# A change to a kernel

A Trainium2 kernel in raw Bass. Each change is traced through the code before it is run; then its result is given, and at the end why.

## The inputs

From the reference program:

~~~python
D_MODEL = 1024
BATCH = 1
SEQ = 512
DEPTH = 2
DEEPNORM_ALPHA = (2 * DEPTH) ** 0.25
DEEPNORM_BETA = (8 * DEPTH) ** -0.25
LN_EPS = 1e-5
ROPE_THETA = 500000.0
ROPE_FRACTION = 4
RWKV_HEAD_DIM = 64
RWKV_DIM = D_MODEL // 2
RWKV_HEADS = RWKV_DIM // RWKV_HEAD_DIM
DECAY_LORA = max(32, int(round(1.8 * D_MODEL ** 0.5 / 32)) * 32)
ICLR_LORA = max(32, int(round(1.8 * D_MODEL ** 0.5 / 32)) * 32)
GATE_LORA = max(32, int(round(0.6 * D_MODEL ** 0.8 / 32)) * 32)
RWKV_GN_EPS = 64e-5
RWKV_PROJ_COLS = 3 * RWKV_DIM + DECAY_LORA + ICLR_LORA + GATE_LORA
MOBA_HEAD_DIM = 128
MOBA_WIDTH = D_MODEL - RWKV_DIM
MOBA_HEADS = MOBA_WIDTH // MOBA_HEAD_DIM
MOBA_BLOCK = 256
MOBA_TOPK = 3
MOBA_Q_CHUNK = 16
AB_IN_COLS = RWKV_PROJ_COLS + 3 * MOBA_WIDTH
AB_OUT_COLS = RWKV_DIM + MOBA_WIDTH
DIL_PAIRS = ((128, 1), (512, 4), (2048, 16))
DIL_GROUPS = len(DIL_PAIRS)
DIL_HEAD_DIM = 128
DIL_HEADS = D_MODEL // DIL_HEAD_DIM
C_WIDTH = DIL_HEADS * DIL_HEAD_DIM
def setup_inputs(seed=0):
    out = dict(first_inputs(seed))
    for name, value in second_inputs(seed + 1).items():
        if name != "x":
            out[name + "_2"] = value
    return out
def setup_inputs(seed=0):
    import zlib
    import numpy as np
    out = dict(_drawn_inputs(seed))
    spreads = {}
    factors = {'ab_w_up': 8.0,
     'ab_a0': 6.435,
     'ab_k_k': 156.455,
     'ab_k_a': 8.0,
     'ab_lnx_g': 8.0,
     'ab_lnx_b': 8.0,
     's5_lambda_re_2': 200.0,
     'mix_gain_2': 3.59,
     'ln_mix_post_2': 3.131,
     'ln_ffn_pre_2': 3.376,
     'ln_ffn_post_2': 48.163,
     's5_lambda_im_2': 24.221,
     's5_b_re_2': 33.704,
     's5_b_im_2': 34.184,
     's5_c_re_2': 34.68,
     's5_c_im_2': 33.864,
     's5_log_dt_2': 24.345}
    for name, (base, spread) in spreads.items():
        noise = np.random.default_rng([zlib.crc32(name.encode()), seed]).standard_normal(out[name].shape)
        drawn = base * np.exp(spread * noise) if base else spread * noise
        out[name] = jnp.asarray(drawn.astype(out[name].dtype))
    for name, factor in factors.items():
        out[name] = (out[name] * factor).astype(out[name].dtype)
    return out
~~~

## The kernel

This version passes the check below. Parts that the changes do not touch are left out, as marked.

~~~python
from collections import namedtuple
from contextlib import ExitStack
import numpy as np
import concourse.bass as bass
from concourse import mybir
F32 = mybir.dt.float32
F32R = mybir.dt.float32r
BF16 = mybir.dt.bfloat16
ALU = mybir.AluOpType
ACT = mybir.ActivationFunctionType
AX = mybir.AxisListType
P = 128
# ... lines 13 to 42 left out
PARAM_COLS = {"mix": 15, "w0": 4, "a0": 4, "kk": 4, "ka": 4, "rk": 4, "gng": 4, "gnb": 4,
# ... lines 44 to 52 left out
TILE = 4 * T
# ... lines 54 to 98 left out
class Core:
# ... lines 100 to 140 left out
    def param(self, name, j=None):
        a, b = PARAM_AT[name]
        return self.params[:, a:b] if j is None else self.params[:, a + j:a + j + 1]
# ... lines 144 to 160 left out
    def __init__(self, core, name, at=None, end=None):
        core.stage += 1
        self.core, self.nc, self.tag = core, core.nc, f"{name}{core.stage}_"
# ... lines 164 to 188 left out
        self.cleared, self.core.to_clear = self.core.to_clear, []
# ... lines 190 to 201 left out
def done(eng, ins, sem):
    ins.then_inc(sem, 1)
    COUNTS[sem.name] = COUNTS.get(sem.name, 0) + 1
# ... lines 205 to 208 left out
    done(act, act.activation(out, out, ACT.Exp, scale=-0.5), sem)
# ... lines 210 to 219 left out
class Plain(Evac):
    def __init__(self, Z, off=0):
        self.Z, self.off = Z, off
    def act(self, act, core, b, i):
        act.activation(self.Z[:, b + self.off, :], core.bank(i), ACT.Copy).then_inc(core.freed(i), 1)
class Scaled(Evac):
    def __init__(self, Z, off, rms, scale=1.0):
        self.Z, self.off, self.rms, self.scale = Z, off, rms, scale
# ... lines 228 to 246 left out
    def __init__(self, hh, hl, n, before=None):
        self.hh, self.hl, self.before = hh, hl, before
# ... lines 249 to 271 left out
class Gated(Evac):
# ... lines 273 to 275 left out
    def setup(self, st, tag):
        line = st.core.line
        self.gate, self.up, self.prod, self.sg = (line[i] for i in (SQ0, SQ1, SUM, SSUM))
        self.s = st.sems("sig both prod hidden_hi hidden_lo", tag)
    def act(self, act, core, b, i):
# ... lines 281 to 284 left out
        act.activation(self.sg[:], self.gate[:], ACT.Sigmoid).then_inc(self.s.sig, 1)
        act.wait_ge(self.s.prod, n)
        act.activation(self.hh[:, n - 1, :], self.prod[:], ACT.Copy).then_inc(self.s.hidden_hi, 1)
    def dve(self, dve, core, b, i):
# ... lines 289 to 294 left out
        dve.tensor_tensor(self.gate[:], core.bank(i - 1), inv, ALU.mult).then_inc(core.freed(i - 1), 1)
# ... lines 296 to 298 left out
        dve.tensor_tensor(self.up[:], self.up[:], self.gate[:], ALU.mult).then_inc(self.s.both, 1)
# ... lines 300 to 307 left out
class Shift(Evac):
# ... lines 309 to 315 left out
    def act(self, act, core, b, i):
# ... lines 317 to 320 left out
        act.activation(self.tmp[b % 2][:, 1:T + 1], core.bank(i), ACT.Copy).then_inc(core.freed(i), 1)
    def dve(self, dve, core, b, i):
# ... lines 323 to 334 left out
        dve.scalar_tensor_tensor(self.Z[:, z, :], diff[:], core.param("mix", z), tmp[:, 1:T + 1], ALU.mult, ALU.add).then_inc(self.s.mixed, 1)
SWAP = list(range(16, 32)) + list(range(16))
class MobaTiles(Evac):
# ... lines 338 to 342 left out
    def act(self, act, core, b, i):
        h, r = divmod(b, 3)
        act.activation(self.Z[:, 15 + 4 * r + h, :], core.bank(i), ACT.Copy, scale=1.0 if r else P ** -0.5).then_inc(core.freed(i), 1)
# ... lines 346 to 362 left out
class Moba:
    FROM = 3
    def __init__(self, core, st, Z, O, tiles, cast):
        self.core, self.Z, self.O, self.tiles, self.cast = core, Z, O, tiles, cast
# ... lines 367 to 375 left out
        core, s = self.core, self.s
# ... lines 377 to 386 left out
        core, s = self.core, self.s
# ... lines 388 to 396 left out
        core, s = self.core, self.s
# ... lines 398 to 404 left out
        core, s = self.core, self.s
# ... lines 406 to 424 left out
    def act(self, act, j):
        core, s = self.core, self.s
        if self.item(j - 2) and self.item(j - 2)[2] == NT - 1:
            i, h, qb = self.item(j - 2)
            act.wait_ge(s.mixed, i + 1)
            act.activation(self.O[:, 4 + h, :], core.psum[6], ACT.Copy).then_inc(s.mixed_out, 1)
        if self.item(j - 1):
# ... lines 432 to 436 left out
            act.activation(self.probt[:, 0:n], core.psum[4][:, 0:n], ACT.Copy).then_inc(s.turned_out, 1)
        if self.item(j):
            i, h, qb = self.item(j)
            if qb == 0:
# ... lines 441 to 443 left out
                act.activation(self.vtok[h % 2], core.psum[5].rearrange("p (b k) -> p b k", k=P), ACT.Copy).then_inc(s.vtok_out, 1)
# ... lines 445 to 450 left out
        core, s = self.core, self.s
# ... lines 452 to 460 left out
class RwkvInputs:
    def __init__(self, core, st, Z, small, norm, gate, AR, elast, shift, moba):
        self.core, self.Z, self.shift, self.moba, self.norm = core, Z, shift, moba, norm[:]
        self.small, self.gate, self.AR, self.elast = small, gate, AR, elast[:]
# ... lines 465 to 479 left out
        core, s = self.core, self.s
# ... lines 481 to 518 left out
    def act(self, act, j):
        core, s, Z = self.core, self.s, self.Z
# ... lines 521 to 529 left out
        if j in (19, 20):
            for c in (2 * j - 38, 2 * j - 37):
                act.wait_ge(s.rate_in, c + 1)
                act.activation(self.a[:, c, :], core.psum[self.RATE_BANKS[c]], ACT.Sigmoid, bias=core.param("a0", c)).then_inc(s.rate, 1)
        if j == 21:
            for c in range(4):
                act.wait_ge(s.decay_in, c + 1)
                act.activation(self.lw[:, c, :], core.psum[self.DECAY_BANKS[c]], ACT.Sigmoid, bias=core.param("w0", c)).then_inc(s.decay, 1)
# ... lines 538 to 548 left out
        if j == 26:
# ... lines 550 to 554 left out
            for c in range(4):
                act.wait_ge(s.gate_in, c + 1)
                act.activation(self.gate[:, c, :], core.bank(self.moba.b0 + 23 + c), ACT.Copy).then_inc(s.gate_out, 1)
    def dve(self, dve, j):
        core, s, k, a, kk = self.core, self.s, self.k, self.a, self.kk
        if 15 <= j < 19:
# ... lines 561 to 563 left out
            dve.tensor_scalar(kk[:, c, :], k[:, c, :], core.param("kk", c), None, ALU.mult).then_inc(s.kk_raw, 1)
        if j == 21:
# ... lines 566 to 568 left out
            for c in range(4):
# ... lines 570 to 572 left out
                dve.tensor_scalar(self.temp, a[:, c, :], -1.0, core.param("ka", c), ALU.add, ALU.mult).then_inc(s.rate_less, 1)
# ... lines 574 to 580 left out
        if j == 23:
# ... lines 582 to 586 left out
            for c in range(4):
                dve.scalar_tensor_tensor(self.rk[c], self.r[:, c, :], core.param("rk", c), k[:, c, :], ALU.mult, ALU.mult).then_inc(s.rk, 1)
# ... lines 589 to 612 left out
class Late:
    def __init__(self, core, st, tag):
        self.core = core
# ... lines 616 to 629 left out
        core = self.core
        pe.wait_ge(self.summed, 3)
        pe.matmul(core.psum[MEAN_BANK], core.const("mean"), self.squares[:, 0, :], start=True, stop=True).then_inc(self.total, 1)
    def act(self, act):
        core = self.core
        act.wait_ge(self.total, 1)
        inv_root(act, core.line[INV2][:], core.psum[MEAN_BANK], self.inv, core.param("eps_rms"))
# ... lines 637 to 639 left out
class LayerNorm:
    shifts = True
    def __init__(self, core, st, tag, gain, bias, parts, rms=False, spill=None):
        self.core, self.gain, self.bias, self.spill = core, gain, bias, spill
# ... lines 644 to 655 left out
        core = self.core
# ... lines 657 to 659 left out
        core, s, mean = self.core, self.s, self.core.const("mean")
# ... lines 661 to 665 left out
        core, s, mean = self.core, self.s, self.core.const("mean")
# ... lines 667 to 673 left out
        core, s, Y = self.core, self.s, self.core.Y
# ... lines 675 to 687 left out
    def act_block(self, act, b):
        core, s = self.core, self.s
        for k in {0: (), 1: (0, 1)}.get(b, (b,)):
# ... lines 691 to 697 left out
        core, s, Y, line = self.core, self.s, self.core.Y, self.core.line
# ... lines 699 to 707 left out
    def act_tail(self, act):
        core, s, line = self.core, self.s, self.core.line
# ... lines 710 to 712 left out
        inv_root(act, line[INV][:], line[INV2][:], s.inv, core.param("eps_ln"))
        for k in range(KD):
# ... lines 715 to 717 left out
            act.activation(self.xh[:, k, :], y, ACT.Identity, bias=core.param(bias, k), scale=core.param(gain, k)).then_inc(s.src_hi, 1)
            act.activation(core.X[:, k, :], y, ACT.Identity, bias=core.param(self.bias, k), scale=core.param(self.gain, k)).then_inc(s.x, 1)
# ... lines 720 to 724 left out
    def dve_tail(self, dve):
        core, s, Y, line = self.core, self.s, self.core.Y, self.core.line
# ... lines 727 to 731 left out
        def low(k):
# ... lines 733 to 735 left out
            if self.late:
                dve.scalar_tensor_tensor(self.xl[:, k, :], core.X[:, k, :], core.param("pre", k), hi, ALU.mult, ALU.subtract).then_inc(s.src_lo, 1)
# ... lines 738 to 753 left out
class RmsPost:
    shifts = False
    def __init__(self, core, st, tag, post, parts=None, pre=None, restored=None):
        self.core, self.post, self.pre, self.restored = core, post, pre, restored
# ... lines 758 to 765 left out
        core, s = self.core, self.s
# ... lines 767 to 769 left out
        core, s = self.core, self.s
# ... lines 771 to 777 left out
        core, s = self.core, self.s
# ... lines 779 to 785 left out
        core, s, line = self.core, self.s, self.core.line
# ... lines 787 to 795 left out
    def act_tail(self, act):
        core, s, line = self.core, self.s, self.core.line
        act.wait_ge(s.e2, 1)
        inv_root(act, line[INV][:], core.psum[SQUARE_BANK], s.inv, core.param("eps_rms"))
        if self.late:
            for k in range(KD):
                act.wait_ge(s.x, k + 1)
                act.activation(self.xh[:, k, :], core.X[:, k, :], ACT.Copy, scale=core.param(self.pre, k)).then_inc(s.src_hi, 1)
                self.late.square(act, k)
    def dve_tail(self, dve):
        core, s, X, Y, line = self.core, self.s, self.core.X, self.core.Y, self.core.line
        def low(k):
            dve.wait_ge(s.src_hi, k + 1)
            dve.scalar_tensor_tensor(self.xl[:, k, :], X[:, k, :], core.param(self.pre, k), self.xh[:, k, :].bitcast(F32),
                                     ALU.mult, ALU.subtract).then_inc(s.src_lo, 1)
        def norm(k):
            dve.scalar_tensor_tensor(Y[:, k, :], Y[:, k, :], core.param(self.post, k), line[INV][:], ALU.mult, ALU.mult).then_inc(s.normed, 1)
# ... lines 813 to 833 left out
class Split:
# ... lines 835 to 840 left out
    def high(self, act, k):
        if self.landed:
            act.wait_ge(self.landed[k], 16)
        act.activation(self.xh[:, k, :], self.src[:, k, :], ACT.Copy).then_inc(self.src_hi, 1)
# ... lines 845 to 851 left out
        self.src_lo, self.before = lo, before
# ... lines 853 to 857 left out
    def __init__(self, core, st, tag, n_blocks, kts, segments, source, norm=None, beside=(), ring=GEMM_BANKS, ahead=()):
        self.core, self.source, self.norm, self.beside = core, source, norm, beside
# ... lines 860 to 880 left out
class Chain:
    def __init__(self, core, st, parts, aside=None, aside_at=8, split_before=False, split_on=False):
        self.core, self.parts, self.aside, self.aside_at = core, parts, aside, aside_at
# ... lines 884 to 889 left out
        core = self.core
# ... lines 891 to 895 left out
        core, upto = self.core, min(self.splits + RAW, len(self.core.stream))
        for u in range(core.n_loaded, upto):
            self.load(sp, u)
        core.n_loaded = upto
    def high(self, act, u):
        core = self.core
        n = core.stream[u][1] * P
        act.wait_ge(core.w_landed[u % RAW], 16 * (u // RAW + 1))
        act.activation(core.w_hi[u % SLOTS][:, 0:n], core.raw[u % RAW][:, 0:n], ACT.Copy).then_inc(core.hi_ready, 1)
    def low(self, dve, u):
        core = self.core
# ... lines 907 to 910 left out
    def act(self, act):
        core, first = self.core, self.parts[0].source
        for i in self.head:
            self.high(act, self.u0 + i)
            for k in {0: (0,), 1: range(1, KD)}.get(i, ()):
# ... lines 916 to 943 left out
    def dve(self, dve):
        core, first = self.core, self.parts[0].source
# ... lines 946 to 948 left out
        for i in self.head:
            self.low(dve, self.u0 + i)
            for k in {0: (0,), 1: range(1, KD)}.get(i, ()):
# ... lines 952 to 985 left out
        core = self.core
# ... lines 987 to 1021 left out
        core, src = self.core, part.source
# ... lines 1023 to 1073 left out
def rwkv(core, Z, O, gate, AR, elast):
# ... lines 1075 to 1085 left out
    with Stage(core, "rwkv", at=at_of("S") + 8 * TILE, end=end_of("W") - 4 * TILE) as st:
# ... lines 1087 to 1089 left out
        states, SAs = Q[:, 0], Q[:, 1]
        starts = st.sb("starts", [P, 2, 4, C])
        squares, inverse = st.sb("squares", [P, T]), st.sb("inverse", [P, 2, T])
        centred = st.sb("centred", [P, C])
        r, k, v = Z[:, 0:4, :], Z[:, 4:8, :], Z[:, 8:12, :]
        lw, a, kk = Z[:, 15:19, :], Z[:, 19:23, :], Z[:, 23:27, :]
        at, rt = AR[:, :, :, 0, :], AR[:, :, :, 1, :]
        bt, kt, bonus = chunked(a), chunked(k), O[:, 0:4, :]
        Nt, X, XT = grouped(kk), grouped(k), grouped(Y[:, 0:4, :])
        Arb, Aak, Ark = grouped(lw), grouped(a), grouped(r)
        s = st.sems("bonus_ready shifted gated gate_scaled const_ready "
                    "tok tok_out pairs masked x_level x_first "
                    "q_ready q_out x_prod x_sum x_turned "
                    "d_ready d_out xd_ready xd_out a_ready a_out sa_ready sa_out h_ready h_out start_ready states_in y_ready y_out "
                    "squared var log inv y_scaled")
        PAIR_BANKS, TOK_BANKS = (slice(0, 2), slice(2, 4)), (slice(4, 6), slice(6, 8))
        PAIR_BANK, TOK_BANK = ((0, 1), (2, 3)), ((4, 5), (6, 7))
        Q_BANK, X_BANK, D_BANKS, XD_BANKS = (6, 7), (2, 3), (4, 5, 4, 5), (0, 1, 4, 5)
        SA_BANKS, H_BANKS, Y_BANKS = slice(0, 2), slice(2, 4), slice(4, 6)
        H_BANK, Y_BANK, VAR_BANK = (2, 3), (4, 5), 6
        TOK = [("b", 0), ("k", 0), ("a", 0), ("b", 1), ("k", 1), ("a", 1), ("v", 0), ("v", 1)]
        TOK_IN = {"b": bt, "k": kt, "a": at, "v": chunked(v)}
        TOK_OUT = {"b": tokB, "k": tokK, "a": tokA, "v": tokV}
        tok_at = lambda what, a: TOK.index((what, a)) + 1
        SPANS = [(0, 1), (2, 3), (4, 5), (6,), (7,)]
        DONE = [2, 4, 6, 7, 8]
        def span_of(flat, i, n=None):
            if len(SPANS[i]) == 1:
                return flat[:, 256 * (i % 2):256 * (i % 2) + 256].rearrange("p (c t) -> p c t", t=C)
            both = flat.rearrange("p (c n t) -> p c n t", n=2, t=C)
            return both if n is None else both[:, :, n % 2]
        def chunks_of(ap, i):
            n = SPANS[i][0]
            return ap[:, :, n] if len(SPANS[i]) == 1 else ap[:, :, n:n + 2]
        two_banks = lambda banks: core.banks[:, banks, 0:2 * C].rearrange("p b (q t) -> p q b t", t=C)
        def lvl(name, i):
            m = core.const(name)[:, i * C:(i + 1) * C]
            return m.rearrange("p (o u t) -> p o u t", o=1, u=1).broadcast_to([P, 2, 4, C])
        in_group = lambda bank: core.psum[bank].rearrange("p (b m t) -> p b m t", b=2, t=C)
        of_bank = lambda b, m: slice((4 * b + m) * C, (4 * b + m + 1) * C)
        in_chunk = [(b, m, e) for b in range(2) for m in range(4) for e in range(2)]
        block = st.block()
        ident = core.const("ident")
        @block.scalar
        def _(act):
            for i, (what, c) in enumerate(TOK):
                act.wait_ge(s.tok, i + 1)
                act.activation(TOK_OUT[what][:, 2 * c:2 * c + 2], core.banks[:, TOK_BANKS[i % 2], :].rearrange("p b (n t) -> p b n t", t=C),
                               ACT.Copy).then_inc(s.tok_out, 1)
            act.wait_ge(s.bonus_ready, 1)
            for c in range(4):
                act.activation(O[:, c, :], O[:, c, :], ACT.Identity, bias=core.param("gnb", c)).then_inc(s.shifted, 1)
                act.wait_ge(s.d_ready, c + 1)
                act.activation(Aak[:, groups[c][0], groups[c][1]], in_group(D_BANKS[c]), ACT.Copy).then_inc(s.d_out, 1)
            for c in range(4):
                act.wait_ge(s.xd_ready, c + 1)
                act.activation(Aak[:, groups[c][0], groups[c][1]], in_group(XD_BANKS[c]), ACT.Copy).then_inc(s.xd_out, 1)
            def answer(n):
                act.wait_ge(s.y_ready, n + 1)
                banks = H_BANKS if n == NCH - 1 else Y_BANKS
                act.activation(paired(at[:, :, n]), two_banks(banks), ACT.Copy).then_inc(s.y_out, 1)
            def square(n):
                i = min(n // 2, 3) + (n == 7)
                if i:
                    act.wait_ge(s.var, i if i < 4 else 3)
                act.wait_ge(s.y_out, n + 1)
                act.activation(span_of(squares, i, n), at[:, :, n], ACT.Square).then_inc(s.squared, 1)
            def logs(i):
                inv = span_of(inverse[:, i % 2], i)
                act.wait_ge(s.var, i + 1)
                if i > 1:
                    act.wait_ge(s.y_scaled, 3 * (i - 2) + 1)
                width = 4 * C * len(SPANS[i])
                src = core.psum[VAR_BANK][:, 0:width]
                src = src.rearrange("p (c t) -> p c t", t=C) if len(SPANS[i]) == 1 else src.rearrange("p (c n t) -> p c n t", n=2, t=C)
                act.activation(inv, src, ACT.Ln, bias=core.param("eps_gn"), scale=1.0 / 64).then_inc(s.log, 1)
                act.wait_ge(s.log, i + 1)
                act.activation(inv, inv, ACT.Exp, scale=-0.5).then_inc(s.inv, 1)
            for n in range(NCH):
                answer(n)
# ... lines 1170 to 1179 stand in the diff
        def _(dve):
            dve.tensor_tensor(bonus, core.banks[:, 3:7, :], v, ALU.mult).then_inc(s.bonus_ready, 1)
            for e in range(2):
                dve.tensor_scalar(centred[half(e)], ident[half(e), 64 * e:64 * e + 64], -1.0 / 64, None, ALU.add).then_inc(s.const_ready, 1)
            def products(p):
                return core.banks[:, PAIR_BANKS[p % 2], :].rearrange("p b (m u) -> p b m u", u=P)
            for a_ in range(2):
                for h in range(2):
                    p, g = 4 * a_ + h, 2 * a_ + h
                    pairs = products(p)
                    dve.wait_ge(s.pairs, p + 1)
                    dve.tensor_tensor(Nt[:, a_, h], pairs[:, :, :, 0:C], lvl("rmask", 0), ALU.mult).then_inc(s.masked, 1)
                    dve.tensor_tensor(Arb[:, a_, h], pairs[:, :, :, C:P], lvl("rmask", 1), ALU.mult).then_inc(s.masked, 1)
                    dve.wait_ge(s.masked, 2 * p + 1)
                    dve.tensor_tensor(XT[:, a_, h], Nt[:, a_, h], lvl("lmask", 0), ALU.mult).then_inc(s.x_level, 1)
                    dve.wait_ge(s.x_level, 2 * g + 1)
                    dve.tensor_tensor(XT[:, a_, h], XT[:, a_, h], lvl("lmask", 6), ALU.add).then_inc(s.x_level, 1)
                dve.wait_ge(s.tok, tok_at("b", a_))
                for h in range(2):
                    p = 4 * a_ + 2 + h
                    pairs = products(p)
                    dve.wait_ge(s.pairs, p + 1)
                    dve.tensor_tensor(Aak[:, a_, h], pairs[:, :, :, 0:C], lvl("rmask", 2), ALU.mult).then_inc(s.masked, 1)
                    dve.tensor_tensor(Ark[:, a_, h], pairs[:, :, :, C:P], lvl("rmask", 3), ALU.mult).then_inc(s.masked, 1)
                dve.wait_ge(s.tok, tok_at("k", a_))
                dve.wait_ge(s.x_level, 4 * a_ + 4)
                for h in range(2):
                    dve.transpose(rows(X[:, a_, h]), rows(XT[:, a_, h])).then_inc(s.x_first, 1)
            for n in range(1, 22):
                if n <= 20:
                    l, c = divmod(n + 3, 4)
                    dve.wait_ge(s.q_ready, n)
                    if n > 2:
                        dve.wait_ge(s.x_prod, n - 2)
                    dve.tensor_tensor(Q[:, c % 2], in_group(Q_BANK[c % 2]), lvl("lmaskt", l), ALU.mult).then_inc(s.q_out, 1)
                if n > 1:
                    c = (n - 2) % 4
                    view, g = in_group(X_BANK[c % 2]), groups[c]
                    dve.wait_ge(s.x_prod, n - 1)
                    if n - 1 <= 16:
                        dve.tensor_tensor(X[:, g[0], g[1]], X[:, g[0], g[1]], view, ALU.add).then_inc(s.x_sum, 1)
                        dve.wait_ge(s.x_sum, n - 1)
                        dve.transpose(rows(XT[:, g[0], g[1]]), rows(X[:, g[0], g[1]])).then_inc(s.x_turned, 1)
                    else:
                        dve.wait_ge(s.x_turned, n - 5)
                        dve.tensor_tensor(XT[:, g[0], g[1]], XT[:, g[0], g[1]], view, ALU.add).then_inc(s.x_sum, 1)
            def question(n):
                i = (n - 1) % 2
                pair = Y_BANKS if n in (3, 4) else slice(6, 8)
                dve.wait_ge(s.a_ready, (n + 1) // 2)
                before = paired(elast[:, :, n - 1:n].broadcast_to([P, 4, C]))
                asked = core.banks[:, pair, 2 * C * i:2 * C * i + 2 * C].rearrange("p b (q t) -> p q b t", t=C)
                dve.tensor_tensor(paired(at[:, :, n]), asked, before, ALU.mult).then_inc(s.a_out, 1)
            def told(n):
                dve.wait_ge(s.sa_ready, n)
                dve.tensor_tensor(paired(SAs[:, n % 2]), two_banks(SA_BANKS), of_chunk(Aak, n), ALU.add).then_inc(s.sa_out, 1)
            def state(n):
                new = states[:, (n + 1) % 2]
                dve.wait_ge(s.h_ready, n + 1)
                if n:
                    dve.wait_ge(s.start_ready, n)
                    dve.tensor_tensor(paired(new), two_banks(H_BANKS), paired(starts[:, n % 2]), ALU.add).then_inc(s.h_out, 1)
                else:
                    dve.tensor_copy(paired(new), two_banks(H_BANKS)).then_inc(s.h_out, 1)
            def start(n):
                dve.wait_ge(s.h_out, n)
                dve.tensor_tensor(starts[:, n % 2], states[:, n % 2], elast[:, :, n - 1:n].broadcast_to([P, 4, C]), ALU.mult).then_inc(s.start_ready, 1)
            def gated(c):
                dve.wait_ge(s.shifted, c + 1)
                dve.tensor_tensor(O[:, c, :], O[:, c, :], gate[:, c, :], ALU.mult).then_inc(s.gated, 1)
            def finish(i, step):
                y, inv = chunks_of(at, i), span_of(inverse[:, i % 2], i)
                o, g = chunks_of(chunked(O[:, 0:4, :]), i), chunks_of(chunked(gate), i)
                if step == 0:
                    dve.wait_ge(s.inv, i + 1)
                    dve.tensor_tensor(y, y, inv, ALU.mult).then_inc(s.y_scaled, 1)
                if step == 1:
                    dve.wait_ge(s.gate_scaled, 4)
                    dve.wait_ge(s.y_scaled, 3 * i + 1)
                    dve.tensor_tensor(y, y, g, ALU.mult).then_inc(s.y_scaled, 1)
                if step == 2:
                    dve.wait_ge(s.y_scaled, 3 * i + 2)
                    dve.tensor_tensor(o, o, y, ALU.add).then_inc(s.y_scaled, 1)
            question(1)
            question(2)
            state(0)
            start(1)
            question(3)
            question(4)
            told(1)
            gated(0)
            state(1)
            start(2)
            told(2)
            question(5)
            question(6)
            state(2)
            start(3)
            gated(1)
            told(3)
            question(7)
            gated(2)
            state(3)
            start(4)
            gated(3)
            told(4)
            finish(0, 0)
# ... lines 1287 to 1297 stand in the diff
            told(7)
            for i, steps in ((1, (1, 2)), (2, (0, 1, 2)), (3, (0, 1, 2)), (4, (0, 1, 2))):
                for step in steps:
                    finish(i, step)
        @block.tensor
        def _(pe):
            def pair(p, of, a_, h):
                banks = PAIR_BANK[p % 2]
                if p == 1:
                    pe.wait_ge(s.bonus_ready, 1)
                if p > 1:
                    pe.wait_ge(s.masked, 2 * (p - 1))
                for m in range(4):
                    for b in range(2):
                        c, n = 2 * a_ + b, 4 * h + m
                        for e in range(2):
                            mm = pe.matmul(core.psum[banks[b]][timed(c, e), m * P:(m + 1) * P], of[half(e), c, n],
                                           AR[half(e), c, n].rearrange("p a t -> p (a t)"), start=True, stop=True)
                mm.then_inc(s.pairs, 1)
            def tok(i):
                what, a_ = TOK[i]
                banks, src = TOK_BANK[i % 2], TOK_IN[what]
                if i < 2:
                    pe.wait_ge(s.bonus_ready, 1)
                else:
                    pe.wait_ge(s.tok_out, i - 1)
                if what == "v":
                    pe.wait_ge(s.const_ready, 2)
                for n in range(NCH):
                    for b in range(2):
                        c = 2 * a_ + b
                        for e in range(2):
                            turn = centred[half(e)] if what == "v" else ident[half(e), 64 * e:64 * e + 64]
                            mm = pe.matmul(core.psum[banks[b]][timed(c, e), n * C:(n + 1) * C], src[half(e), c, n], turn, start=True, stop=True)
                mm.then_inc(s.tok, 1)
            def values_in(g):
                a_, h = groups[g]
                pe.wait_ge(s.masked, 8 * a_ + 6 + 2 * h)
                pe.wait_ge(s.tok_out, tok_at("v", a_))
                if g > 1:
                    pe.wait_ge(s.d_out, g - 1)
                for b, m, e in in_chunk:
                    c, n = 2 * a_ + b, 4 * h + m
                    mm = pe.matmul(core.psum[D_BANKS[g]][timed(c, e), of_bank(b, m)], of_head(Aak, c, e, n), tokV[timed(c, e), c, n], start=True, stop=True)
                mm.then_inc(s.d_ready, 1)
            pair(0, bt, 0, 0)
            pair(1, bt, 0, 1)
            tok(0)
            tok(1)
            pair(2, kt, 0, 0)
            pair(3, kt, 0, 1)
            tok(2)
            pair(4, bt, 1, 0)
            pair(5, bt, 1, 1)
            tok(3)
            tok(4)
            pair(6, kt, 1, 0)
            pair(7, kt, 1, 1)
            tok(5)
            tok(6)
            tok(7)
            for g in range(2):
                values_in(g)
            def level_products(n, g):
                last = n > 16
                a_, h = groups[g]
                pe.wait_ge(s.q_out, n)
                if n > 4:
                    pe.wait_ge(s.x_turned, n - 4)
                if n > 2:
                    pe.wait_ge(s.x_sum, n - 2)
                for b, m, e in in_chunk:
                    c, rows_ = 2 * a_ + b, timed(2 * a_ + b, e)
                    q, xt = Q[rows_, g % 2, b, m], XT[rows_, a_, h, b, m]
                    mm = pe.matmul(core.psum[X_BANK[g % 2]][rows_, of_bank(b, m)], q if last else xt, xt if last else q, start=True, stop=True)
                mm.then_inc(s.x_prod, 1)
            n = 0
            for l in range(1, 6):
                for g in range(4):
                    n += 1
# ... lines 1378 to 1410 left out
            def told(n):
                pe.wait_ge(s.a_out, n)
                pe.wait_ge(s.h_out, n)
                for c, q, b, e in heads:
                    mm = pe.matmul(core.psum[b][timed(c, e), q * C:(q + 1) * C], at[half(e), c, n], states[half(e), n % 2, c], start=True, stop=True)
                mm.then_inc(s.sa_ready, 1)
# ... lines 1417 to 1456 left out
            told(1)
# ... lines 1458 to 1464 left out
            told(2)
# ... lines 1466 to 1472 left out
            for n in range(3, NCH - 1):
                told(n)
# ... lines 1475 to 1482 left out
            told(7)
# ... lines 1484 to 1498 left out
class GateRows:
    AT = 5
    def __init__(self, core, st, x):
        self.core, self.x = core, x
# ... lines 1503 to 1510 left out
    def act(self, act, j):
        core, s, x, l = self.core, self.s, self.x, self.l
        if j == self.AT:
            core.wait_left(act, self.b0 + 2)
            act.activation(x, x, ACT.Identity, bias=core.param("gateb")).then_inc(s.biased, 1)
# ... lines 1516 to 1522 left out
        core, s, x, l, cum, parts, mid = self.core, self.s, self.x, self.l, self.cum, self.parts, self.mid
# ... lines 1524 to 1553 left out
class Forget:
    FROM = 8
    def __init__(self, core, st, q, k, v, gates, at):
        self.core, self.q, self.k, self.v, self.gates = core, q, k, v, gates
# ... lines 1558 to 1574 left out
        core, s = self.core, self.s
# ... lines 1576 to 1588 left out
        core, s = self.core, self.s
# ... lines 1590 to 1599 left out
        core, s = self.core, self.s
# ... lines 1601 to 1624 left out
    def act(self, act, j):
        core, s = self.core, self.s
        i = self.item(j)
        if 0 <= i < 2:
            act.wait_ge(s.vturned, i + 1)
            act.activation(self.vtok[i][:], core.psum[7].rearrange("p (b k) -> p b k", k=P), ACT.Copy).then_inc(s.vtok_out, 1)
        if 1 <= i <= 16:
# ... lines 1632 to 1635 left out
            act.activation(self.probt[:, 0:(qb + 1) * P], core.psum[7][:, 0:(qb + 1) * P], ACT.Copy).then_inc(s.turned_out, 1)
# ... lines 1637 to 1643 left out
        if 1 <= i <= 16:
# ... lines 1645 to 1647 left out
            act.activation(self.v[rows, h // 2, qb * P:(qb + 1) * P], core.psum[7][rows, 0:P], ACT.Copy).then_inc(s.mixed_out, 1)
# ... lines 1649 to 1651 left out
        core, s = self.core, self.s
# ... lines 1653 to 1672 left out
class Prepare:
    LOGS, SUMS, CONV = 19, 20, 21
    def __init__(self, core, st, Z, scan, to):
        self.core, self.Z, self.scan, self.to = core, Z, scan, to
        self.s = st.sems("log logsig b conv delta", "late_")
    def act(self, act, j):
        core, s, tmp, f = self.core, self.s, self.to.first, self.Z[:, 2:4, :]
# ... lines 1680 to 1687 left out
    def dve(self, dve, j):
        core, s, tmp, b, f = self.core, self.s, self.to.first, self.to.b, self.Z[:, 2:4, :]
# ... lines 1690 to 1696 left out
        if 0 <= c < 4:
            conv, z = self.to.conv[:, c, :], self.Z[:, 10 + c, :]
            tap = lambda k: core.param("conv", 4 * c + k)
# ... lines 1700 to 1735 left out
class Mlstm:
    def __init__(self, core, st, Z, source, low, conv, at):
        self.core, self.Z, self.conv = core, Z, conv
# ... lines 1739 to 1761 left out
        core, s, ml = self.core, self.s, slice(32, 36)
# ... lines 1763 to 1771 left out
        core, s = self.core, self.s
# ... lines 1773 to 1784 left out
        core, s = self.core, self.s
# ... lines 1786 to 1794 left out
    def values(self, act):
        core, s = self.core, self.s
        for h in range(4):
            c, rows = h // 2, HALF_ROWS[h % 2]
            act.wait_ge(s.vt, c + 1)
            act.activation(self.vaug[:, h, :, rows], core.psum[3 + c].rearrange("p (b k) -> p b k", k=P)[:, :, rows], ACT.Copy).then_inc(s.vt_out, 1)
        act.wait_ge(s.vt, 3)
        act.activation(self.gtok[:], core.psum[5][:, 0:4 * NT].rearrange("p (b k) -> p b k", k=4), ACT.Copy).then_inc(s.gt_out, 1)
# ... lines 1803 to 1818 left out
        core, s = self.core, self.s
# ... lines 1820 to 1840 left out
        scale = 1.0 if c < 2 else 64 ** -0.5
        dve.scalar_tensor_tensor(conv[:, c, :], conv[:, c, :], scale, self.sig[:, c, :], ALU.mult, ALU.mult).then_inc(s.silu, 1)
    def product(self, dve, i):
        core, s = self.core, self.s
# ... lines 1845 to 1857 left out
        core, s = self.core, self.s
# ... lines 1859 to 1861 left out
class Hgrn:
    LEVELS = (1, 2, 4, 8, 16, 32)
    def __init__(self, core, st, Z, made):
        self.core, self.b = core, made.b
# ... lines 1866 to 1880 left out
    def values_out(self, act, c):
        act.wait_ge(self.s.tok, c + 1)
        act.activation(self.tokV[:, c], self.core.psum[c].rearrange("p (n t) -> p n t", t=C), ACT.Copy).then_inc(self.s.tok_out, 1)
    def keys_out(self, act, c):
        act.wait_ge(self.s.tok, 3 + c)
        act.activation(self.tokK[:, c], self.core.psum[2].rearrange("p (n t) -> p n t", t=C), ACT.Copy).then_inc(self.s.tok_out, 1)
# ... lines 1887 to 1899 left out
    def out(self, act, c):
        act.wait_ge(self.s.o_ready, 1)
        act.activation(self.core.Y[:, 2 + c, :], self.core.psum[c], ACT.Copy).then_inc(self.s.o_out, 1)
# ... lines 1903 to 1938 left out
        core, s = self.core, self.s
# ... lines 1940 to 1953 left out
        core, s = self.core, self.s
# ... lines 1955 to 1992 left out
        core, s = self.core, self.s
# ... lines 1994 to 2002 left out
        core, s = self.core, self.s
# ... lines 2004 to 2016 left out
class HeadTiles(Evac):
# ... lines 2018 to 2029 left out
    def act(self, act, core, b, i):
# ... lines 2031 to 2040 left out
        act.activation(self.laid(r, z), self.timed(r, core.bank(i)), ACT.Copy, scale=P ** -0.5 if r < 3 else 1.0).then_inc(core.freed(i), 1)
# ... lines 2042 to 2057 left out
class Dilated:
# ... lines 2059 to 2064 left out
        self.core, self.ring = core, ring
# ... lines 2066 to 2088 left out
        core, s, identb = self.core, self.s, self.core.mask("identb")
# ... lines 2090 to 2117 left out
        core, s, v = self.core, self.s, self.tile(h, 4)
# ... lines 2119 to 2128 left out
        core, s = self.core, self.s
# ... lines 2130 to 2136 left out
        core, s = self.core, self.s
# ... lines 2138 to 2145 left out
        core, s = self.core, self.s
# ... lines 2147 to 2181 left out
    def act(self, act, j):
        core, s = self.core, self.s
# ... lines 2184 to 2187 left out
        for h, _ in self.heads_at(j, (1,)):
# ... lines 2189 to 2191 left out
            act.activation(self.rekeyed.rearrange("p (c j) -> p c j", c=4), self.tile(h, 3).rearrange("p (j c) -> p c j", c=4),
                           ACT.Copy).then_inc(s.rekeyed, 1)
        for h, half in self.heads_at(j, (4, 5)):
# ... lines 2195 to 2198 left out
            act.activation(to, core.psum[5].rearrange("p (b k) -> p b k", k=P), ACT.Copy).then_inc(s.vtok_out, 1)
        for h, n in self.heads_at(j, (6, 7, 8)):
# ... lines 2201 to 2204 left out
            act.activation(self.probt[:, cols], core.psum[4][:, cols], ACT.Copy).then_inc(s.turned_out, 1)
# ... lines 2206 to 2221 left out
        for h, _ in self.heads_at(j, (9,)):
            act.wait_ge(s.mixed, 3 * h + 3)
            act.activation(self.in_time(self.xh[:, h, :]), self.result(), ACT.Copy).then_inc(s.src_hi, 1)
    def dve(self, dve, j):
        core, s = self.core, self.s
# ... lines 2227 to 2269 left out
class S5Finish:
    def __init__(self, core, st, at):
        self.core = core
# ... lines 2273 to 2297 left out
    def gated(self, dve, j):
# ... lines 2299 to 2302 left out
    def normed(self, dve, j):
# ... lines 2304 to 2306 left out
        dve.scalar_tensor_tensor(y, y, self.core.param("gain", j), self.inv[:], ALU.mult, ALU.mult).then_inc(s.normed, 1)
# ... lines 2308 to 2320 left out
    def inverse(self, act):
        s, inv = self.s, self.inv
        act.wait_ge(s.total, 1)
        act.activation(inv[:], self.core.psum[6], ACT.Ln, bias=self.core.param("eps_rms"), scale=1.0 / 256).then_inc(s.inv, 1)
        act.wait_ge(s.inv, 1)
        act.activation(inv[:], inv[:], ACT.Exp, scale=-0.5).then_inc(s.inv, 1)
    def gate(self, pe, j):
        core, s = self.core, self.s
# ... lines 2329 to 2335 left out
        core, s = self.core, self.s
# ... lines 2337 to 2341 left out
class HeadNorms:
    ORDER = (4, 5, 2, 6, 3, 7)
    GATES = {2: 4, 3: 5, 6: 14, 7: 15}
    def __init__(self, core, st, Z, scan, hgrn, mlstm):
        self.core, self.Z, self.hgrn, self.mlstm = core, Z, hgrn, mlstm
# ... lines 2347 to 2349 left out
        self.s = st.sems("sig silu squared total log inv gated normed", "norm_")
# ... lines 2351 to 2361 left out
    def inverse(self, act, k):
# ... lines 2363 to 2367 left out
        act.activation(inv[:], self.core.psum[2], ACT.Ln, bias=self.core.param("eps_rms"), scale=1.0 / 64).then_inc(s.log, 1)
# ... lines 2369 to 2382 left out
    def gate(self, dve, k):
# ... lines 2384 to 2388 left out
        dve.scalar_tensor_tensor(y, y, self.core.param("gain", k), self.sig[k][:], ALU.mult, ALU.mult).then_inc(s.gated, 1)
    def scale(self, dve, k):
# ... lines 2391 to 2393 left out
        if k in self.GATES:
            dve.wait_ge(s.gated, i - 1)
            dve.tensor_tensor(y, y, inv, ALU.mult).then_inc(s.normed, 1)
        else:
            dve.scalar_tensor_tensor(y, y, self.core.param("gain", k), inv, ALU.mult, ALU.mult).then_inc(s.normed, 1)
def late_mixers(core, Z, gates, made):
    with Stage(core, "late") as st:
# ... lines 2401 to 2481 left out
        def _(dve):
# ... lines 2483 to 2493 left out
            scan.gated(dve, 0)
            scan.gated(dve, 1)
# ... lines 2496 to 2543 left out
            norms.gate(dve, 2)
            norms.gate(dve, 6)
# ... lines 2546 to 2554 left out
            norms.gate(dve, 3)
# ... lines 2556 to 2561 left out
            norms.gate(dve, 7)
            norms.scale(dve, 7)
        @block.tensor
        def _(pe):
# ... lines 2566 to 2568 left out
            scan.gate(pe, 0)
            scan.gate(pe, 1)
# ... lines 2571 to 2628 left out
def s5_steps(core, st, at, params_in):
# ... lines 2630 to 2633 left out
    def act_side(act):
        act.wait_ge(params_in, 16)
        done(act, act.activation(one("dt"), core.param("ldt"), ACT.Exp), s.dt)
# ... lines 2637 to 2641 left out
    def dve_side(dve):
# ... lines 2643 to 2646 left out
        tt(core.param("gpre"), core.param("ln2g1"), core.param("pre"), ALU.mult)
        tt(core.param("bpre"), core.param("ln2b1"), core.param("pre"), ALU.mult)
        li = core.param("lim")
        ts(one("lr"), core.param("lre"), -1e-4, None, ALU.min)
# ... lines 2651 to 2680 left out
def s5_tables(core, st, cs, sn, Cc):
# ... lines 2682 to 2688 left out
    def pool(gp):
# ... lines 2690 to 2692 left out
        cre, cim = m3(core.param("cre")), m3(core.param("cim"))
# ... lines 2694 to 2732 left out
class S5Scan:
# ... lines 2734 to 2737 left out
        self.core, self.u, self.sn, self.cs, self.Cc, self.BT = core, u, sn, cs, Cc, BT
# ... lines 2739 to 2749 left out
        core, s = self.core, self.s
# ... lines 2751 to 2783 left out
    def dve(self, dve, j):
        core, s, back = self.core, self.s, self.back
# ... lines 2786 to 2811 left out
        for i in range(2):
            if j == self.OUTPUT_AT[4 * i + 3] + 1:
                dve.wait_ge(s.x_used, 4 * i + 4)
                dve.scalar_tensor_tensor(self.u[:, i, :], self.u[:, i, :], core.param("s5d", i), core.psum[6], ALU.mult, ALU.add).then_inc(s.out, 1)
# ... lines 2816 to 2830 left out
def load_and_project(core, Z, O, small, norm, gate, AR, elast):
    with Stage(core, "load") as st:
# ... lines 2833 to 2840 left out
        inputs = RwkvInputs(core, st, Z, small, norm, gate, AR, elast, shift, moba)
        segments = [(12, tiles), (15, shift)]
        product = Product(core, st, "in_", 27, (KD,), segments, Split(st, core.X, (xh, xl), x_in), beside=(moba, inputs), ring=(0, 1, 2, 7))
        def pool(gp):
            gp.dma_start(core.params[:, 0:PARAM_N], core.io["params"]).then_inc(core.params_in, 16)
            for n, v in (("eps_ln", LN_EPS), ("eps_gn", GN_EPS), ("eps_rms", RMS_EPS)):
                gp.memset(core.param(n), v).then_inc(s.set_eps, 1)
# ... lines 2848 to 2857 left out
        Chain(core, st, [product]).run(st, pool=pool, scalar_first=x_tiles)
def up(core, st, tag, parts, source, h, before=None):
# ... lines 2860 to 2863 left out
def down(core, st, tag, parts, h, first, made=None, norm=None):
# ... lines 2865 to 2876 left out
        Chain(core, st, parts, aside=steps, aside_at=18, split_on=True).run(st, pool=ln1.pool)
# ... lines 2878 to 2884 left out
        down(core, st, 1, parts, h, False, made, norm=ln2)
# ... lines 2886 to 2899 left out
        Chain(core, st, parts, split_before=True, split_on=True).run(st, pool=pool)
# ... lines 2901 to 2929 left out
        Chain(core, st, parts, split_before=True).run(st, pool=pool, scalar_first=scan.load)
# ... lines 2931 to 2951 left out
        Chain(core, st, parts).run(st, pool=pool, sync=sync, scalar_first=restore, scalar_last=scalar_last)
def program(nc, io):
    with ExitStack() as ctx:
        core = Core(nc, io, ctx)
# ... lines 2956 to 2962 left out
        gate = place("rwkv_gate", [P, 4, T], end_of("W") - 4 * TILE)
        AR = place("rwkv_AR", [P, 4, NCH, 2, C], at_of("S"))
        elast = place("rwkv_elast", [P, 4, NCH], at_of("H") + 4 * TILE)
        load_and_project(core, Z, O, small, norm, gate, AR, elast)
        rwkv(core, Z, O, gate, AR, elast)
# ... lines 2968 to 2989 left out
def layout(i):
# ... lines 2991 to 3004 left out
    W = 256
# ... lines 3006 to 3012 left out
    gate, up, down = a["w_ffn_gate_2"][0], a["w_ffn_up_2"][0], a["w_ffn_down_2"][0]
    fh = FT * P
    for h in range(2):
        both = np.stack([m[:, h * fh:(h + 1) * fh].reshape(D, FT, P) for m in (gate, up)], 2)
# ... lines 3017 to 3028 left out
    for n, key in (("w0", "ab_w0"), ("a0", "ab_a0"), ("kk", "ab_k_k"), ("ka", "ab_k_a"), ("gng", "ab_lnx_g"), ("gnb", "ab_lnx_b"),
# ... lines 3030 to 3067 left out
~~~

## The check

Each version is built for the chip and then run in the instruction-level simulator with its race detector on. The run must end, and the outputs must be finite and agree with the reference within bounds. A version can fail by a data race, a semaphore race, a deadlock, NaN or inf, wrong values, a read of memory that it has not written, or a refusal by the build. The simulator fills memory that was never written with NaN and refuses most reads of bytes that still belong to an earlier tile.

## Change 1, to the kernel above

~~~diff
--- before.py
+++ after.py
@@ -1170,10 +1170,9 @@
                 if n in (2, 4, 6):
                     logs(n // 2 - 1)
                 square(n)
-                if n == 2:
-                    for c in range(4):
-                        act.wait_ge(s.gated, c + 1)
-                        act.activation(gate[:, c, :], gate[:, c, :], ACT.Copy, scale=core.param("gng", c)).then_inc(s.gate_scaled, 1)
+            for c in {2: (0,), 3: (1, 2, 3)}.get(n, ()):
+                act.wait_ge(s.gated, c + 1)
+                act.activation(gate[:, c, :], gate[:, c, :], ACT.Copy, scale=core.param("gng", c)).then_inc(s.gate_scaled, 1)
             logs(3)
             logs(4)
         @block.vector
@@ -1287,11 +1286,11 @@
             state(4)
             start(5)
             told(5)
-            finish(0, 1)
             state(5)
             start(6)
+            finish(0, 1)
+            told(6)
             finish(0, 2)
-            told(6)
             finish(1, 0)
             state(6)
             start(7)
~~~

### Trace

1. The diff has two hunks.
   - Hunk 1, scalar queue of `rwkv`: the block under `if n == 2:` that scales `gate[:, c, :]` by `gng` and increments `s.gate_scaled` is replaced by `for c in {2: (0,), 3: (1, 2, 3)}.get(n, ()):`. It touches SBUF `gate`, the wait on `s.gated`, and the count of `s.gate_scaled`.
   - Hunk 2, vector queue: `finish(0, 1)` moves from before `state(5)` to after `start(6)`, and `told(6)` moves ahead of `finish(0, 2)`. It touches `at`, `O`, `SAs`, `s.y_scaled`, `s.sa_out`. No bank, shape or tile changes.

2. Hunk 1, nesting. `square(n)` and `if n in (2, 4, 6):` stand 16 columns in, inside `for n in range(NCH):`. The new `for c in` stands 12 columns in, the column of `logs(3)` and of `for n` itself. So it is a sibling of the chunk loop, and runs once, after the loop has ended.

3. The value of `n` there. The definition of `NCH` is left out, but `SPANS = [(0, 1), (2, 3), (4, 5), (6,), (7,)]` covers chunks 0 to 7, and `square` treats `n == 7` as the last, so `NCH` is 8. Do `answer`, `square` or `logs` rebind `n`? No: in `answer(n)` and `square(n)` it is a parameter, and `logs(i)` does not use it. After the loop `n` is 7.

4. Running the new loop: `{2: (0,), 3: (1, 2, 3)}.get(7, ())` gives `()`. The body is emitted zero times. On trip n = 2 the scalar queue now gets `answer(2)`, `logs(0)`, `square(2)` only; on n = 3, `answer(3)`, `square(3)`; on n = 7, `answer(7)`, `square(7)`, then `logs(3)`, `logs(4)`. There is no build-time name error, since `n` exists.

5. Who else raises `s.gate_scaled`? The name comes from `st.sems(...)` of this stage. In the printed lines its only increment was the removed `.then_inc(s.gate_scaled, 1)`, reissued in the body that never runs. Left-out lines of the stage fall in or after the tensor block; no printed line there raises it. Its value stays 0.

6. Who waits on it? `finish(i, step)` at step 1 has `dve.wait_ge(s.gate_scaled, 4)`. The first such call is now `finish(0, 1)` after `start(6)`. It asks for 4 with the value at 0.

7. Is that wait actually reached, or does something stop earlier? The vector queue before it is `told(5)`, `state(5)`, `start(6)`. `state(5)` needs `h_ready` 6 and `start_ready` 5; `start(6)` needs `h_out` 6, which `state(5)` gives. `finish(0, 0)` needs `s.inv` 1, from `logs(0)` on trip n = 2, still emitted. None of these depends on the scaling. The removed waits on `s.gated` only held the scalar queue; `gated(0..3)` on VectorE still wait on `s.shifted`, raised before the chunk loop. So the vector queue arrives and stops.

8. Hunk 2 on its own. Does `told(6)` behind `finish(0, 1)` form a cycle even with the scaling present? `told(6)` needs `sa_ready` 6; PE's `told(6)` needs `a_out` 6 and `h_out` 6, both raised earlier on the vector queue by `question(6)` and `state(5)`. `finish(0, 1)` would need only scaling done by trip 3. No cycle arises from the move. `finish(0, 2)` after `told(6)` still waits `y_scaled` 2, and the data differ: `told(6)` writes `SAs[:, 0]`, `finish(0, 2)` writes `O`.

9. Consequence of the stop. The Trainium skill's PSUM page gives VectorE a strict FIFO queue, so `told(6)`, `state(6)` and everything behind the wait never issue. `sa_out` stays at 5 and `h_out` at 6. PE's printed `told(7)` waits `h_out` 7 and cannot pass, and no other queue can release the vector one either, since nothing raises `gate_scaled`.

10. Weighing: the unscaled `gate` would give wrong values, but step 1 of `finish` never runs, so no output can be compared. No newly unordered access precedes the stop. The certain, schedule-independent fault is the wait for `gate_scaled >= 4` with no producer. The forecast is a hang in the `rwkv` stage.

Verdict before the run: it deadlocks (chance of passing: 2 in 100).

### Result

The version deadlocked.

~~~text
DeadlockException: Deadlock detected!
simulate(): machine quiescent with 41 timeline(s) still parked — deadlock:
  Core 0: DVE is stuck at I-2253 (EventSemaphore, just before kernel.py:1258): 
~~~

## Trying a fix

Steps 2 to 6 found it. Line 1258 is the `tensor_tensor(y, y, g, ALU.mult)` in `finish`; DVE's I-2253 before it fits the `gate_scaled` wait. The message is cut after its colon. The `for c in` loop must run inside `for n in range(NCH):`, supplying four increments.

~~~diff
--- before.py
+++ after.py
@@ -1171,7 +1171,7 @@
                     logs(n // 2 - 1)
                 square(n)
-            for c in {2: (0,), 3: (1, 2, 3)}.get(n, ()):
-                act.wait_ge(s.gated, c + 1)
-                act.activation(gate[:, c, :], gate[:, c, :], ACT.Copy, scale=core.param("gng", c)).then_inc(s.gate_scaled, 1)
+                for c in {2: (0,), 3: (1, 2, 3)}.get(n, ()):
+                    act.wait_ge(s.gated, c + 1)
+                    act.activation(gate[:, c, :], gate[:, c, :], ACT.Copy, scale=core.param("gng", c)).then_inc(s.gate_scaled, 1)
             logs(3)
             logs(4)
~~~

Trip 2 now scales column 0 and trip 3 scales columns 1 to 3, so `gate_scaled` reaches 4. The vector queue issues `gated(0)` to `gated(3)` before `finish(0, 0)`, so those waits need nothing behind `finish(0, 1)`. Each `y_scaled` target keeps its meaning, because the `finish` calls keep their order. The remaining risk is a left-out wait of the tensor queue that conflicts with the later scaling or the moved `told(6)`; it looks small. Chance of passing: 93 in 100.

The patched version passed the check.

The pass confirms that the wait in step 1 of `finish` is met once the loop body is emitted. The patch cures the fault: the `gng` scaling returns with the count. It gives up nothing of the change: the split scaling and the order `finish(0, 1)`, `told(6)`, `finish(0, 2)` both stay. Neither hunk was tested alone, and the patched version was not run on a chip.

## Why change 1 failed

The rule comes from the code: a Python loop emits instructions only for the values its selector sees where it stands, and a wait can pass only if enough increments were emitted. Before the change, the block under `if n == 2:` stood inside the chunk loop and ran once for all four `c`. A chip would hang too (not run): the debugging page of the Trainium skill names an unsatisfiable semaphore wait as a cause of hangs.

The trace in hindsight. Steps 2, 3, 4 and 6 decided it, together with step 5's finding that no printed line raises `gate_scaled`; these hold.

Step 5 is false where it says "Left-out lines of the stage fall in or after the tensor block": a left-out stretch also follows `with Stage(core, "rwkv"` directly, before `states, SAs = Q[:, 0], Q[:, 1]`. It precedes the assignment of `s` there, so the finding stands.

Step 7's claim that nothing stops the vector queue earlier rested on left-out PE lines, such as those raising `var` and `h_ready`; the message's location settles it. Step 8's finding that the reordered `finish(0, 1)`, `told(6)` and `finish(0, 2)` make no cycle is borne out in the simulator: the patched version keeps that order and passed. Step 8's "only" is false: `finish(0, 1)` also waits for `y_scaled` 1, which `finish(0, 0)` raises earlier on the same queue, so the finding stands.

To carry over. When a block that increments a semaphore is moved or re-indented relative to a Python loop that emits instructions, evaluate its selector with the loop variable's value at that nesting level, and recount the increments against the waits for them.
